# A change to a kernel

A Trainium2 kernel in Tile. Each change is traced through the code before it is run; then its result is given, and at the end why.

## The inputs

From the reference program:

~~~python
D_MODEL = 1024
BATCH = 1
SEQ = 256
DEPTH = 2
D_MIX = D_MODEL
HEAD_DIM = 64
RWKV_WIDTH = D_MIX // 2
RWKV_HEADS = RWKV_WIDTH // HEAD_DIM
MOBA_WIDTH = D_MIX - RWKV_WIDTH
MOBA_HEADS = MOBA_WIDTH // HEAD_DIM
DECAY_LORA = 64
ICLR_LORA = 64
GATE_LORA = 128
RWKV_PROJ = 3 * RWKV_WIDTH + DECAY_LORA + ICLR_LORA + GATE_LORA
MOBA_PROJ = 3 * MOBA_WIDTH
D_PROJ = RWKV_PROJ + MOBA_PROJ
LNX_EPS = 64e-5
MOBA_BLOCK = 256
MOBA_TOPK = 3
MOBA_Q_CHUNK = 16
REL_BUCKETS = 32
REL_MAX_DISTANCE = 1024
MEM_LEN = 256
XATTN_HEADS = 4
XATTN_HEAD_DIM = D_MODEL // XATTN_HEADS
D_FF = ((8 * D_MODEL // 3 + 127) // 128) * 128
FFN_RES_WEIGHT = 0.5
NORM_EPS = 1e-6
kernel_name = "hybrid_rwkv7_moba_macaron"
_drawn_inputs = setup_inputs
def setup_inputs(seed: int = 0) -> dict:
    key = jax.random.key(seed)
    ks = iter(jax.random.split(key, 40))
    f32 = jnp.float32
    def nrm(shape, scale):
        return scale * jax.random.normal(next(ks), shape, f32)
    def dense(fan_in, fan_out):
        return nrm((DEPTH, fan_in, fan_out), fan_in ** -0.5)
    def gain(n):
        return 1.0 + nrm((DEPTH, n), 0.02)
    W = RWKV_WIDTH
    return {
        "x": nrm((BATCH, SEQ, D_MODEL), 1.0),
        "mem": nrm((BATCH, MEM_LEN, D_MODEL), 1.0),
        "rel_bias": nrm((MOBA_HEADS, REL_BUCKETS), 0.5),
        "final_norm_g": 1.0 + nrm((D_MODEL,), 0.02),
        "ffn1_norm_g": gain(D_MODEL),
        "ffn1_w_in": dense(D_MODEL, 2 * D_FF),
        "ffn1_w_out": dense(D_FF, D_MODEL),
        "mix_norm_g": gain(D_MODEL),
        "w_mix_in": dense(D_MODEL, D_PROJ),
        "w_mix_out": dense(D_MIX, D_MODEL),
        "rwkv_mu": jax.random.uniform(next(ks), (DEPTH, RWKV_PROJ), f32),
        "rwkv_w0": jnp.linspace(-6.0, -1.0, W, dtype=f32)[None, :] + nrm((DEPTH, W), 0.1),
        "rwkv_w_up": nrm((DEPTH, DECAY_LORA, W), 0.5 * DECAY_LORA ** -0.5),
        "rwkv_a0": nrm((DEPTH, W), 0.1),
        "rwkv_a_up": dense(ICLR_LORA, W),
        "rwkv_g_up": dense(GATE_LORA, W),
        "rwkv_k_k": 0.85 + nrm((DEPTH, W), 0.02),
        "rwkv_k_a": 1.0 + nrm((DEPTH, W), 0.02),
        "rwkv_r_k": nrm((DEPTH, RWKV_HEADS, HEAD_DIM), 0.1),
        "rwkv_ln_g": gain(W),
        "rwkv_ln_b": nrm((DEPTH, W), 0.02),
        "xattn_norm_g": gain(D_MODEL),
        "mem_norm_g": gain(D_MODEL),
        "xattn_w_q": dense(D_MODEL, D_MODEL),
        "xattn_w_kv": dense(D_MODEL, 2 * D_MODEL),
        "xattn_w_o": dense(D_MODEL, D_MODEL),
        "ffn2_norm_g": gain(D_MODEL),
        "ffn2_w_in": dense(D_MODEL, 2 * D_FF),
        "ffn2_w_out": dense(D_FF, D_MODEL),
    }
def setup_inputs(seed=0):
    import zlib
    import numpy as np
    out = dict(_drawn_inputs(seed))
    spreads = {}
    factors = {'final_norm_g': 3.007,
     'ffn1_norm_g': 4.018,
     'rwkv_w_up': 2.992,
     'rwkv_a0': 2.693,
     'rwkv_k_k': 8.0,
     'rwkv_k_a': 4.998,
     'rwkv_ln_g': 5.605,
     'rwkv_ln_b': 5.243,
     'xattn_norm_g': 8.0,
     'mem_norm_g': 8.0,
     'ffn2_norm_g': 5.361}
    for name, (base, spread) in spreads.items():
        noise = np.random.default_rng([zlib.crc32(name.encode()), seed]).standard_normal(out[name].shape)
        drawn = base * np.exp(spread * noise) if base else spread * noise
        out[name] = jnp.asarray(drawn.astype(out[name].dtype))
    for name, factor in factors.items():
        out[name] = (out[name] * factor).astype(out[name].dtype)
    return out
~~~

## The kernel

This version passes the check below. Parts that the changes do not touch are left out, as marked.

~~~python
import math
from functools import partial
from itertools import islice
from contextlib import ExitStack, nullcontext
import concourse.bass as bass
import concourse.tile as tile
from concourse import mybir
FT = mybir.dt.float32
FR = mybir.dt.float32r
I32 = mybir.dt.int32
AF = mybir.ActivationFunctionType
OP = mybir.AluOpType
AX = mybir.AxisListType
D = 1024
S = 256
L = 2
DFF = 2816
NB = DFF // 256
KT = D // 128
CH = 64
NCH = S // CH
NORM_EPS = 1e-6
LNX_EPS = 64e-5
DECAY_C = math.exp(-0.5)
NEG = -1e30
XA, XBB, XY = 1.3, 0.0, 1.2
XI, XM, XC, XG = 1.0, 2.6, 1.2, 1.0
SQ = 3
AF_, AO = (7, 5), (3, 3)
HN, HM = 2, ("square", "scaled")
CU = {"b": 1, "ffn": 1, "out": 1, "tail": 2, "a": 2, "q": 2, "qk": 1, "v": 1, "w": 1}
RS = -0.5 * (3.0 / 8.0) ** 3
WB = 5
HEAP = {"e": 15, "xn": 4, "kv": 2, "sv": 2, "mo": 6, "ym": 2}
SMALL = {"k1": 6, "k2": 4, "k3": 2, "k4": 4, "n16": 4, "n8": 4, "n1": 6, "nr": 4}
BANKS = {"acc": 4, "tr": 2, "pm": 2}
G_FFN1, G_MIX, G_XA, G_MEM, G_FFN2 = 0, 8, 16, 24, 32
P_MU, P_W0, P_A0, P_KK, P_KA, P_RK, P_LNG, P_LNB = 40, 54, 58, 62, 66, 70, 74, 78
NPAR = 82
C_ID, C_MB, C_MK, C_BO, C_IND, C_SCAN, C_EYE, C_PAR = 0, 128, 256, 384, 512, 514, 770, 1026
NCON = 1028
def body(tc, ctx, I, out):
    nc = tc.nc
    cons = ctx.enter_context(tc.tile_pool(name="cons", bufs=1))
    wp = ctx.enter_context(tc.tile_pool(name="wp", bufs=1))
    hp = ctx.enter_context(tc.tile_pool(name="hp", bufs=1))
    sp = ctx.enter_context(tc.tile_pool(name="sp", bufs=1))
    ps = ctx.enter_context(tc.tile_pool(name="ps", bufs=1, space=bass.MemoryType.PSUM))
    dr = ctx.enter_context(tc.tile_pool(name="dr", bufs=1, space=bass.MemoryType.DRAM))
    V = nc.vector
    A = nc.scalar
    count = [0]
    loads = []
    marks, hold = {}, []
    def nm(p):
        count[0] += 1
        return f"{p}{count[0]}"
    def H(shape, dt=FT, name="h", tag="e"):
        return hp.tile(shape, dt, name=nm(name), tag=tag, bufs=HEAP[tag])
    def SM(shape, dt=FT, name="s", tag="sm"):
        return sp.tile(shape, dt, name=nm(name), tag=tag, bufs=SMALL.get(tag, 8))
    def BANK(tag):
        return ps.tile([128, 512], FT, name=nm(tag), tag=tag, bufs=BANKS[tag])
    def tt(out_, a, b, op):
        return V.tensor_tensor(out=out_, in0=a, in1=b, op=op)
    def stt(out_, a, s, b, op0, op1):
        V.scalar_tensor_tensor(out_, a, s, b, op0=op0, op1=op1)
    def copy(out_, in_, **k):
        return A.activation(out_, in_, AF.Copy, **k)
    def split(hi, lo, src):
        c = copy(hi, src)
        tt(lo, src, hi.bitcast(FT), OP.subtract)
        return c.ins
    def in_two(z):
        return z[:, 0:256], z[:, 256:512]
    def after(ins):
        return tc.issue_after(ins[0]) if ins else nullcontext()
    def mm(o, a, b, start=True, stop=True):
        nc.tensor.matmul(o, a, b, start=start, stop=stop, skip_group_check=True)
    def mm3(o, a, b, first, last):
        mm(o, a[0], b[0], first, False)
        mm(o, a[0], b[1], False, False)
        mm(o, a[1], b[0], False, last)
    def load(src, cuts, heap=False):
        raw = wp.tile([128, 2048], FT, name=nm("raw"), tag="raw", bufs=2)
        loads.append(nc.sync.dma_start(raw, src).ins)
        halves, pieces = [], []
        for i in range(2):
            if heap:
                hi, lo = (H([128, 1024], FR, "wb") for _ in range(2))
            else:
                hi, lo = (wp.tile([128, 1024], FR, name=nm(t), tag=t, bufs=WB) for t in ("whi", "wlo"))
# ... lines 93 to 98 left out
    def unit(src, cuts, heap=False, behind=()):
        halves, pieces = preload.pop() if preload else load(src, cuts, heap)
        with ExitStack() as st:
            if hold and hold.pop():
                for m in HM:
                    st.enter_context(tc.issue_after(marks[m]))
            for i, z in enumerate(pieces):
                with after(behind if 2 * i >= len(pieces) else []):
                    split(*z)
        return halves
    def rsqrt(v, n, tag):
        r = SM([128, n], name="rs", tag=tag)
        t = SM([128, n], name="rt", tag=tag)
        V.tensor_scalar(r.bitcast(I32), v.bitcast(I32), -0.5, float(0x5F3759DF), op0=OP.mult, op1=OP.add)
        def square():
            if n == 1:
                stt(t, r, v, r, OP.mult, OP.mult)
            else:
                tt(t, r, r, OP.mult)
                tt(t, t, v, OP.mult)
        square()
        stt(t, t, -10.0 / 3.0, t, OP.add, OP.mult)
        stt(r, t, 5.0, r, OP.add, OP.mult)
        square()
        stt(r, t, -3.0 * (8.0 / 3.0) ** 2, r, OP.add, OP.mult)
        return r
    x = [cons.tile([128, D], FT, name=f"x{t}") for t in range(2)]
    con = cons.tile([128, NCON], FT, name="con")
    par = cons.tile([128, L, NPAR], FT, name="par")
    nc.scalar.dma_start(par[:, 0, 0:8], I["params"][:, 0, 0:8])
    ident = con[:, C_ID:C_ID + 128]
    omu = cons.tile([128, L, 14], FT, name="omu")
    aux = cons.tile([128, L, 12], FT, name="aux")
    def constants(i):
        with tc.issue_after(loads[-1]):
            c = slice(128 + 225 * i, 353 + 225 * i)
            nc.sync.dma_start(con[:, c], I["consts"][:, c])
    def aux_params():
        with tc.issue_after(loads[-1]):
            nc.sync.dma_start(par[:, 0, 8:NPAR], I["params"][:, 0, 8:NPAR])
            nc.sync.dma_start(par[:, 1, :], I["params"][:, 1, :])
        V.tensor_scalar(omu, par[:, :, P_MU:P_MU + 14], -1.0, 1.0, op0=OP.mult, op1=OP.add)
        V.tensor_scalar(aux[:, :, 0:4], par[:, :, P_KK:P_KK + 4], -RS, None, op0=OP.mult)
        V.tensor_scalar(aux[:, :, 4:8], par[:, :, P_KA:P_KA + 4], -1.0, None, op0=OP.mult)
        V.tensor_scalar(aux[:, :, 8:12], par[:, :, P_LNG:P_LNG + 4], RS, None, op0=OP.mult)
    def norm_rows(xt):
        ss = SM([128, 2], name="ss", tag="n2")
        for n in range(2):
            junk = SM([128, 512], name="junk", tag="k2")
            marks["square"] = A.activation(junk, xt[:, n * 512:(n + 1) * 512], AF.Square, scale=1.0 / 32.0,
                                           accum_out=ss[:, n:n + 1]).ins
        v = SM([128, 1], name="v", tag="n1")
        V.tensor_scalar(v, ss[:, 0:1], ss[:, 1:2], NORM_EPS, op0=OP.add, op1=OP.add)
        return rsqrt(v, 1, "n1")
    def spread(rs):
        p = BANK("tr")
        for t, r in enumerate(rs):
            rb = SM([128, 128], name="rb", tag="k1")
            V.tensor_scalar(rb, r.to_broadcast([128, 128]), RS, None, op0=OP.mult)
            nc.tensor.transpose(p[:, t * 128:(t + 1) * 128], rb, ident)
        rT = H([128, S], name="rT", tag="mo")
        copy(rT, p[:, 0:S])
        return rT
    def norm_T(xt, t, put):
        r = norm_rows(xt)
        for n in range(2):
            xs = SM([128, 512], name="xs", tag="k2")
            marks["scaled"] = V.tensor_scalar(xs, xt[:, n * 512:(n + 1) * 512], r, RS, op0=OP.mult,
                                              op1=OP.mult).ins
            p = BANK("tr").rearrange("p (k t) -> p k t", k=4)
            for k in range(4):
                nc.tensor.transpose(p[:, k, :], xs[:, k * 128:(k + 1) * 128], ident)
            put(n, p)
    def XT(tag="xn"):
        return [H([128, 2, 2, S], FR, "xt", tag) for _ in range(4)]
    def tok(xT, k, t):
        return tuple(xT[k // 2][:, k % 2, i, t * 128:(t + 1) * 128] for i in range(2))
    def feat(xT, k):
        return tuple(xT[k // 2][:, k % 2, i, :] for i in range(2))
    def put_pair(xT, j, src):
        split(xT[j][:, :, 0, :], xT[j][:, :, 1, :], src)
    def normed(g):
        xT = []
        def do(t, pieces=()):
# ... lines 183 to 185 left out
            def put(n, p):
                for k in range(4):
                    kk = 4 * n + k
                    hi, lo = tok(xT, kk, t)
                    with after(last[-1:]):
                        c = copy(hi, p[:, k, :], scale=g[:, kk:kk + 1]).ins
                    stt(lo, p[:, k, :], g[:, kk:kk + 1], hi.bitcast(FT), OP.mult, OP.subtract)
                    if pieces:
                        with after([c]):
                            last.append(split(*pieces[kk]))
            norm_T(x[t], t, put)
            return last
        return xT, do
    def proj_b(xT, ws):
        ws = [tuple(a.rearrange("p (k n) -> p k n", k=2) for a in h) for h in ws]
        acc = []
        for t in range(2):
            acc.append(BANK("acc"))
            for k in range(KT):
                mm3(acc[t], tok(xT, k, t), tuple(a[:, k % 2, :] for a in ws[k // 2]),
                    k == 0, k == KT - 1)
            yield acc[t]
    ready = []
    def ahead(src, u):
        if u == 0:
            ready.clear()
        ready.extend(unit(src[u], CU["b"], True))
    def col_a(acc, xT, w):
        w = tuple(a.rearrange("p (k m) -> p k m", k=KT) for a in w)
        for k in range(KT):
            mm3(acc, tuple(a[:, k, :] for a in w), feat(xT, k), k == 0, k == KT - 1)
    def proj_a(xT, src, cuts):
        acc = BANK("acc").rearrange("p (c t) -> p c t", c=2)
        for c, w in enumerate(unit(src, cuts)):
            col_a(acc[:, c, :], xT, w)
        return acc
    def proj_out(lhs, src, nk, scale, post, following=None, split_tail=False):
        acc = [[BANK("acc") for _ in range(2)] for _ in range(2)]
        nu = nk // 2
        def do(w, k, t, n):
            mm3(acc[t][n], lhs(k, t), tuple(a[:, n * 512:(n + 1) * 512] for a in w),
                k == 0, k == nk - 1)
# ... lines 228 to 239 left out
        for t in range(2):
# ... lines 241 to 244 left out
            for n in range(2):
# ... lines 246 to 250 left out
                else:
                    tt(xs, acc[t][n], xs, OP.add)
            post(t)
            if t and following is not None:
                hold[:] = [1] * HN
            yield
    def run(gen):
        for _ in gen:
            pass
    def ffn(xT, w_in, w_out, post, following, early=None, first=None, scale=None):
        early = early or {}
        hT = [None] * (DFF // 256)
        def put_h(j, i, p):
            if hT[j] is None:
                hT[j] = H([128, 2, 2, S], FR, "hT")
            split(hT[j][:, i, 0, :], hT[j][:, i, 1, :], p)
        p = BANK("tr").rearrange("p (k t) -> p k t", k=2)
        for t, acc in enumerate(first or proj_b(xT, ready)):
            h = SM([128, 256], name="h", tag="k1")
            A.activation(h, acc[:, 0:256], AF.Silu, **({"scale": scale[0][t]} if scale else {}))
            tt(h, acc[:, 256:512], h, OP.mult)
            for k in range(2):
                nc.tensor.transpose(p[:, k, t * 128:(t + 1) * 128], h[:, k * 128:(k + 1) * 128], ident)
        hT[0] = H([128, 2, 2, S], FR, "hT")
        put_pair(hT, 0, p)
# ... lines 276 to 300 left out
        mems.extend(H([128, 4, S], name="memT", tag="sv") for _ in range(2))
# ... lines 302 to 323 left out
    def mem_load(l):
        if l == 0:
            return mems
        m = [H([128, 4, S], name="memT", tag="sv") for _ in range(2)]
        for n in range(2):
            nc.gpsimd.dma_start(m[n].rearrange("p c t -> p (c t)"), scr_mem[n])
        return m
    def mem_operand(m):
        mT = XT()
        for j in range(4):
            src = m[j // 2][:, 2 * (j % 2):2 * (j % 2) + 2, :]
            copy(mT[j][:, :, 0, :], src)
            marks["memory" if j else "first"] = tt(mT[j][:, :, 1, :], src, mT[j][:, :, 0, :].bitcast(FT), OP.subtract).ins
        return mT
    def xattn(l, xT, kTf, vx, post, following):
# ... lines 339 to 345 left out
        P_ = {}
        def scores(h):
            put_pair(qT, h, proj_a(xT, I["w_q"][l, h], CU["q"]))
            s = BANK("pm").rearrange("p (t m) -> p t m", t=2)
            for t in range(2):
                for k in range(2):
                    mm3(s[:, t, :], tok(qT, 2 * h + k, t), feat(kT, 2 * h + k), k == 0, k == 1)
            m = SM([128, 2], name="m", tag="n2")
            V.tensor_reduce(m, s, axis=AX.X, op=OP.max)
            V.tensor_scalar(m, m, -1.0 / 16.0, None, op0=OP.mult)
            e = SM([128, 2, S], name="e", tag="k2")
# ... lines 357 to 364 left out
        def mixv(h):
            e = P_[h]
            p = BANK("tr").rearrange("p (k t) -> p k t", k=2)
            for t in range(2):
                for k in range(2):
                    nc.tensor.transpose(p[:, k, t * 128:(t + 1) * 128],
                                        e[:, t, k * 128:(k + 1) * 128], ident)
            pT = tuple(SM([128, 2, S], FR, name="pT", tag="k2") for _ in range(2))
            split(pT[0], pT[1], p)
            o = BANK("pm").rearrange("p (c t) -> p c t", c=2)
            for c in range(2):
                for k in range(2):
# ... lines 377 to 382 left out
        for h in range(4):
            scores(h)
            if h:
                mixv(h - 1)
        og = proj_out(lambda k, t: tok(oT, k, t), I["w_o"][l], KT, None, post, following)
        next(og)
        mixv(3)
        run(og)
    scr_t = dr.tile([8, 384], FT, name="scr_t")
    scr_b = dr.tile([128, 8 * 384], FT, name="scr_b")
    table = []
    def bias_load():
        oh = SM([32, S], name="oh", tag="k2")
        rel = SM([32, 8], name="rel", tag="n16")
        table.extend((rel, oh))
        with tc.issue_after(loads[-1]):
            nc.sync.dma_start(oh, I["onehot"])
            nc.sync.dma_start(rel, I["rel_t"])
    def moba_bias():
        rel, oh = table
        u = SM([8, 384], name="u", tag="k2")
        V.memset(u[:, 256:384], NEG)
        p = BANK("pm")
        mm(p[0:8, 0:S], rel, oh)
        copy(u[:, 0:S], p[0:8, 0:S], scale=8.0)
        nc.gpsimd.dma_start(scr_t, u)
    def bias_copies(i):
        t = scr_t[:, :]
        with tc.issue_after(loads[-1]):
            nc.gpsimd.dma_start(scr_b[16 * i:16 * i + 16],
                                bass.AP(tensor=t.tensor, offset=t.offset, ap=[[0, 16], [1, 8 * 384]]))
    def moba(qT, kT, v, yT):
        scr = scr_b[:, :]
        cols = (slice(0, 128), slice(128, 384))
        probs, pTs = {}, {}
        def load_bias(p):
            if p < 4:
                bias[p] = SM([128, 2, S], name="bp", tag="k3")
                nc.gpsimd.dma_start(bias[p], bass.AP(
                    tensor=scr.tensor, offset=scr.offset + 2 * p * 384 + 127,
                    ap=[[8 * 384 - 1, 128], [384, 2], [1, S]]))
        bias = {}
        load_bias(0)
        yield 0.0
        def scores(p):
            load_bias(p + 1)
            s = [BANK("acc") for _ in range(2)]
            for t in range(2):
                for e in range(2):
                    r = half(e)
                    mm(s[e][:, cols[t]], qT[p // 2][r, p % 2, t * 128:(t + 1) * 128],
                       kT[p // 2][r, p % 2, 0:(t + 1) * 128])
            probs[p] = []
# ... lines 436 to 448 left out
        def turned(p):
            lg = probs.pop(p)
            q = [BANK("acc")[:, 0:384].rearrange("p (k t) -> p k t", k=3) for _ in range(2)]
            for e in range(2):
                for k in range(3):
                    nc.tensor.transpose(q[e][:, k, :], lg[e][:, k * 128:(k + 1) * 128], ident)
            pT = [SM([128, 3, 128], name="mpT", tag="k4") for _ in range(2)]
            for e in range(2):
                copy(pT[1 - e], q[1 - e])
            pTs[p] = pT
        def values(p):
            pT = pTs.pop(p)
            o = BANK("acc")
            for t in range(2):
                for k in range(t + 1):
                    for e in range(2):
                        h = 2 * p + e
                        mm(o[half(e), t * 128:(t + 1) * 128], v[k][:, h * 64:h * 64 + 64],
                           pT[e][:, t + k, :], k == 0, k == t)
            split(yT[0][:, p, :], yT[1][:, p, :], o[:, 0:S])
        scores(0)
        yield 1.0
        for p in range(4):
            if p < 3:
                scores(p + 1)
                yield 1.0
            turned(p)
            yield 0.7
            values(p)
            yield 1.0
    scr_mem = dr.tile([2, 128, D], FT, name="scr_mem")
    UA = cons.tile([128, 16, 32], FT, name="UA")
    nc.gpsimd.memset(UA, 0.0)
    def half(e):
        return slice(e * 64, e * 64 + 64)
    def rwkv(l, xT, yT):
        P = lambda c, p: par[:, l, c + p:c + p + 1]
        X = lambda c, p: aux[:, l, c + p:c + p + 1]
        f2 = lambda z: z.rearrange("p c t -> p (c t)")
        ch = lambda z: z.rearrange("p c (n t) -> p c n t", n=NCH)
        ups = H([128, 1024], name="ups")
        nc.gpsimd.dma_start(ups, I["ups"][l])
        def shifted(u, dst):
            acc = proj_a(xT, I["w_mixa"][l, u], CU["a"])
            for c in range(2):
                ct = 2 * u + c
                copy(dst[:, c, :], acc[:, c, :], scale=omu[:, l, ct:ct + 1])
                stt(dst[:, c, 1:S], acc[:, c, 0:S - 1], P(P_MU, ct), dst[:, c, 1:S], OP.mult, OP.add)
        wa = SM([128, 2, S], name="wa", tag="k2")
        shifted(0, wa)
        A.activation(wa[0:64, 0, :], wa[0:64, 0, :], AF.Tanh)
        A.activation(wa[:, 1, :], wa[:, 1, :], AF.Sigmoid)
        k, r, v = (H([128, 4, S], name="rkv") for _ in range(3))
        shifted(1, k[:, 0:2])
        sg, a, g, G1 = (H([128, 4, S], name=n) for n in ("sg", "a", "g", "G1"))
        low = [[BANK(tag).rearrange("p (c t) -> p c t", c=2) for _ in range(2)] for tag in ("pm", "tr")]
        for p in range(4):
            for which in range(2):
                rr = half(which)
                mm(low[p // 2][which][:, p % 2, :], ups[rr, p * 128:(p + 1) * 128], wa[rr, 0, :])
        for p in range(4):
            for which in range(2):
                A.activation((sg, a)[which][:, p, :], low[p // 2][which][:, p % 2, :], AF.Sigmoid,
                             bias=P((P_W0, P_A0)[which], p))
        for j in range(2):
            ac = BANK("acc").rearrange("p (c t) -> p c t", c=2)
            for c in range(2):
                p = 2 * j + c
                mm(ac[:, c, :], ups[:, 512 + p * 128:512 + (p + 1) * 128], wa[:, 1, :])
            for c in range(2):
                V.tensor_scalar(G1[:, 2 * j + c, :], ac[:, c, :], X(8, 2 * j + c), None, op0=OP.mult)
            copy(g[:, 2 * j:2 * j + 2, :], ac)
        shifted(2, k[:, 2:4])
        kk = H([128, 4, S], name="kk")
        sq = H([128, 4, S], name="sq")
        for p in range(4):
            V.tensor_scalar(kk[:, p, :], k[:, p, :], X(0, p), None, op0=OP.mult)
        A.activation(sq, kk, AF.Square, scale=1.0 / RS)
        Lc = H([128, 4, S], name="Lc")
        for p in range(4):
            V.tensor_tensor_scan(Lc[:, p, :], con[:, C_SCAN:C_SCAN + S], sg[:, p, :], 0.0,
                                 op0=OP.mult, op1=OP.add)
        G = H([128, 4, S], name="G")
        A.activation(G, Lc, AF.Exp, scale=-DECAY_C)
        Gi = H([128, 4, S], name="Gi")
        A.activation(Gi, Lc, AF.Exp, scale=DECAY_C)
        shifted(3, r[:, 0:2])
        pn = BANK("pm")
        for t in range(2):
            for p in range(4):
                mm(pn[:, t * 8 + 2 * p:t * 8 + 2 * p + 2], sq[:, p, t * 128:(t + 1) * 128],
                   con[:, C_IND:C_IND + 2])
        nv = SM([128, 16], name="nv", tag="n16")
        V.tensor_scalar(nv, pn[:, 0:16], 1e-24, None, op0=OP.max)
        rn = rsqrt(nv, 16, "n16")
        rb = H([128, 16, 64], name="rb")
        V.tensor_copy(rb, rn[:, :, None].to_broadcast([128, 16, 64]))
        km = H([128, 4, S], name="km")
        for p in range(4):
            A.activation(km[:, p, :], a[:, p, :], AF.Identity, bias=X(4, p), scale=P(P_KA, p))
        stt(f2(km), f2(km), 1.0, f2(k), OP.add, OP.mult)
        shifted(4, r[:, 2:4])
        for j in range(2):
            nb = BANK("tr").rearrange("p (c t) -> p c t", c=2)
            for c in range(2):
                for t in range(2):
                    s0 = t * 8 + 2 * (2 * j + c)
                    nc.tensor.transpose(nb[:, c, t * 128:(t + 1) * 128], rb[:, s0:s0 + 2, :], ident)
            tt(kk[:, 2 * j:2 * j + 2, :], nb, kk[:, 2 * j:2 * j + 2, :], OP.mult)
        stt(f2(a), f2(a), -1.0, f2(kk), OP.mult, OP.mult)
        shifted(5, v[:, 0:2])
        shifted(6, v[:, 2:4])
        pv = lambda z, cp: ch(z)[:, :, 2 * cp:2 * cp + 2, :].rearrange("p c n t -> p n c t")
        uc = lambda e: slice(e * 64, e * 64 + 64)
        dc = lambda e: slice((1 - e) * 64, (1 - e) * 64 + 64)
        BK = [H([128, 2, 4, 128], name="BK") for _ in range(2)]
        for cp in range(2):
            tt(BK[cp][:, :, :, 0:64], pv(a, cp), pv(Gi, cp), OP.mult)
            tt(BK[cp][:, :, :, 64:128], pv(km, cp), pv(Gi, cp), OP.mult)
        BV = km
        for p in range(4):
            stt(BV[:, p, :], r[:, p, :], P(P_RK, p), km[:, p, :], OP.mult, OP.mult)
        ZL = [[None, None] for _ in range(2)]
        for cp in range(2):
            two = lambda z: ch(z)[:, :, 2 * cp:2 * cp + 2, :]
            tt(two(kk)[:, :, :, 1:64], two(kk)[:, :, :, 1:64], two(G)[:, :, :, 0:63], OP.mult)
            tt(two(r), two(r), two(G), OP.mult)
            for e in range(2):
                hs = half(e)
                ZL[e][cp] = H([128, 2, 4, 128], name="ZL")
                copy(ZL[e][cp][hs, :, :, uc(e)], pv(kk, cp)[hs])
                copy(ZL[e][cp][hs, :, :, dc(e)], pv(r, cp)[hs])
        yield XA
        yield XBB
        XB = [H([128, 2, 4, 128], name="XB") for _ in range(2)]
        BT = [H([128, 2, 4, 128], name="BT") for _ in range(2)]
        quads = [slice(32 * b, 32 * b + 32) for b in range(4)]
        UD = SM([128, 16, 4, 4, 2], name="UD", tag="k2")
        pxs = [None] * NCH
        for c in range(NCH):
            cp, cc = divmod(c, 2)
            for d in range(2 if cc == 0 else 0):
                pxs[c + d] = [BANK(("pm", "tr")[d]).rearrange("p (c t) -> p c t", c=4) for _ in range(2)]
                for p in range(4):
                    for e in range(2):
                        hs = half(e)
                        for i in range(2):
                            mm(pxs[c + d][i][half(e ^ i), p, :], BK[cp][hs, d, p, half(i)], ZL[e][cp][hs, d, p, :])
            tt(XB[cp][:, cc], pxs[c][0], con[:, None, C_MB:C_MB + 128].to_broadcast([128, 4, 128]), OP.mult)
            for e in range(2):
                ho = half(1 - e)
                tt(ZL[e][cp][ho, cc], pxs[c][1][ho], con[ho, None, C_MK:C_MK + 128].to_broadcast([64, 4, 128]),
                   OP.mult)
            yield 2 * XY
            if cc:
                for b in range(4):
                    c0 = (b // 2) * 64 + (b % 2) * 32
                    z = XB[cp][quads[b], :, :, c0:c0 + 32]
                    copy(UD[quads[b], :, 2 * cp:2 * cp + 2].rearrange("p i n c b -> p (n c) b i"),
                         z.rearrange("p n c (b i) -> p (n c) b i", b=2))
                    r16 = slice(32 * b, 32 * b + 16)
                    nc.gpsimd.tensor_copy(UA[r16, cp * 8:cp * 8 + 8, 16:32],
                                          z[0:16, :, :, 16:32].rearrange("p n c t -> p (n c) t"))
        yield None
        UT = SM([128, 16, 2, 16], name="UT", tag="k2")
        V.transpose(UT.rearrange("p i b j -> p (i b j)"), UD.rearrange("p i n c b -> p (i n c b)"))
        both = SM([128, 512], name="both", tag="k2")
        ub, mb = (z.rearrange("p (a b) -> p a b", a=16) for z in in_two(both))
        ud, md = (z.rearrange("p (x r) -> p x r", x=2)[:, :, c:c + 128].rearrange(
            "p x (a b) -> p x a b", a=8)[:, :, :, c:c + 8] for z, c in ((both[:, 0:272], 0), (both[:, 240:512], 8)))
        par2 = [con[:, C_PAR + i:C_PAR + i + 1] for i in range(2)]
        ubT = ub.rearrange("p i j -> p j i")
        V.tensor_scalar(ubT, UT[:, :, 0, :], par2[0], None, op0=OP.mult)
        stt(ubT, UT[:, :, 1, :], par2[1], ubT, OP.mult, OP.add)
        nc.gpsimd.tensor_copy(mb, con[:, C_EYE:C_EYE + 256].rearrange("p (a b) -> p a b", a=16))
        for c in range(NCH):
            cp, cc = divmod(c, 2)
            pb = BANK(("tr", "pm")[cc]).rearrange("p (c t) -> p c t", c=4)
            for p in range(4):
                nc.tensor.transpose(pb[:, p, :], BK[cp][:, cc, p, :], ident)
            copy(BT[cp][:, cc, :, 0:64], pb[:, :, 0:64])
            for e in range(2):
                copy(BT[cp][half(1 - e), cc, :, 64:128], pb[half(e), :, 64:128])
        for i in range(6, -1, -1):
            n = 7 - i
            if n == 1:
                V.tensor_copy(md[:, :, 7, 6], ud[:, :, 6, 7])
                continue
            pr = SM([128, 2, n, n], name="pr", tag="k1")
            with after([marks["memory"]] if n == 2 else []):
                tt(pr, md[:, :, i + 1:8, i + 1:8],
                   ud[:, :, i, None, i + 1:8].to_broadcast([128, 2, n, n]), OP.mult)
            V.tensor_reduce(md[:, :, i + 1:8, i], pr, axis=AX.X, op=OP.add)
            yield 2 * XI
        lo, hi = slice(0, 8), slice(8, 16)
        pr = SM([128, 8, 8, 8], name="pr", tag="k2")
        um2 = SM([128, 8, 8], name="um2", tag="k1")
        tt(pr, mb[:, hi, None, hi].to_broadcast([128, 8, 8, 8]),
           ub[:, None, lo, hi].to_broadcast([128, 8, 8, 8]), OP.mult)
        V.tensor_reduce(um2, pr, axis=AX.X, op=OP.add)
        yield 2 * XI
        pr = SM([128, 8, 8, 8], name="pr", tag="k2")
        tt(pr, um2[:, :, None, :].to_broadcast([128, 8, 8, 8]),
           mb[:, lo, lo].rearrange("p l c -> p c l")[:, None, :, :].to_broadcast([128, 8, 8, 8]), OP.mult)
        V.tensor_reduce(mb[:, hi, lo], pr, axis=AX.X, op=OP.add)
        M, W2 = (SM([128, 16, 32], name=n, tag="k2") for n in ("M", "W2"))
        for z, zz in ((mb.rearrange("p a b -> p b a"), M), (mb, W2)):
            ex = SM([128, 16, 2, 16], name="ex", tag="k2")
            for b in range(2):
                V.tensor_scalar(ex[:, :, b, :], z, par2[b], None, op0=OP.mult)
            marks["inverse"] = V.transpose(zz.rearrange("p n (b i) -> p i n b", b=2), ex.rearrange("p i b j -> p (i b j)")).ins
        W = H([128, 16, 64], name="W")
        for e in range(2):
            nc.gpsimd.memset(W[e * 64 + 32:e * 64 + 64, :, 0:32], 0.0)
        SV = []
        pvt = []
        def values(c):
            if c >= NCH:
                return
            sv = H([128, 4, 2, 2, 64], name="SV", tag="sv")
            t, f = divmod(c, 2)
            if f == 0:
                pvt[:] = [BANK("tr").rearrange("p (c t) -> p c t", c=4)]
                for p in range(4):
                    nc.tensor.transpose(pvt[0][:, p, :], v[:, p, t * 128:(t + 1) * 128], ident)
            for e in range(2):
                copy(sv[half(1 - e), :, e, :, :],
                     pvt[0][half(f), :, None, e * 64:e * 64 + 64].to_broadcast([64, 4, 2, 64]))
            SV.append(sv)
        values(0)
        for e in range(2):
            nc.gpsimd.memset(SV[0][half(e), :, e, 0, :], 0.0)
        hq = [slice(e * 64, e * 64 + 32) for e in range(2)]
        hr = [slice(e * 64 + 32, e * 64 + 64) for e in range(2)]
        def inverse(cp):
            ix = slice(cp * 8, cp * 8 + 8)
            at = lambda i: cp * 8 + i
            T1, TB = (SM([128, 8, 32], name=n, tag="k1") for n in ("T1", "TB"))
            p1 = BANK("tr")[:, 0:256].rearrange("p (c t) -> p c t", c=8)
            for i in range(8):
                for q in quads:
                    mm(p1[q, i, :], UA[q, at(i), :], M[q, at(i), :])
            copy(T1, p1)
            yield XM
            p2, p3 = (z.rearrange("p (c t) -> p c t", c=8) for z in in_two(BANK("tr")))
            for i in range(8):
                for q in hq:
                    mm(p3[q, i, :], W2[q, at(i), :], T1[q, i, :])
            for q in hq:
                tt(M[q, ix, :], p3[q], M[q, ix, :], OP.add)
            yield XM / 2
            for i in range(8):
                for q in quads:
                    mm(p2[q, i, :], T1[q, i, :], W2[q, at(i), :])
            for z, c in ((hr, slice(32, 64)), (hq, slice(0, 32))):
                for q in z:
                    tt(W[q, ix, c], p2[q], W2[q, ix, :], OP.add)
            yield XM / 2
            p4 = BANK("tr")[:, 0:256].rearrange("p (c t) -> p c t", c=8)
            for i in range(8):
                for e in range(2):
                    mm(p4[hr[e], i, :], XB[cp][hq[e], i // 4, i % 4, e * 64 + 32:e * 64 + 64],
                       M[hq[e], at(i), :])
            for e in range(2):
                copy(TB[hr[e]], p4[hr[e]])
            yield XM
            p5 = BANK("tr")[:, 0:256].rearrange("p (c t) -> p c t", c=8)
            for i in range(8):
                for e in range(2):
                    mm(p5[hq[e], i, :], TB[hr[e], i, :], W[hr[e], at(i), 32:64])
            for e in range(2):
                copy(W[hq[e], ix, 32:64], p5[hq[e]])
# ... lines 721 to 724 left out
        for j in range(2):
            pb = BANK("pm").rearrange("p (c t) -> p c t", c=2)
            for c in range(2):
                mm(pb[:, c, :], con[:, C_BO:C_BO + 128], BV[:, 2 * j + c, :])
            tt(BV[:, 2 * j:2 * j + 2, :], pb, v[:, 2 * j:2 * j + 2, :], OP.mult)
        for p in range(4):
            stt(BV[:, p, :], BV[:, p, :], P(P_LNB, p), g[:, p, :], OP.add, OP.mult)
# ... lines 732 to 734 left out
        def chunk(c):
            cp, cc = divmod(c, 2)
            pz = BANK("pm").rearrange("p (c e t) -> p c e t", c=4, e=2)
            sv = SV[c]
            def from_state(part):
                for p in range(4):
                    for e in range(2):
                        o = half(e ^ part)
                        mm(pz[o, p, part, :], ZL[e][cp][:, cc, p, o], sv[:, p, e, 0, :], part == 0 and p == 0,
                           False)
            from_state(0)
            R = SM([128, 4, 64], name="R", tag="k1")
# ... lines 747 to 749 left out
            yield XC
            pa = BANK("pm").rearrange("p (s c t) -> p s c t", s=2, c=4)
            for p in range(4):
                for e in range(2):
                    mm(pa[half(e), 0, p, :], W[half(e), c * 4 + p, :], R[half(e), p, :])
            copy(sv[half(0), :, 0, 1, :], pa[half(0), 0])
            V.tensor_copy(sv[half(1), :, 1, 1, :], pa[half(1), 0])
            yield XC
            from_state(1)
            if c < NCH - 1:
                for p in range(4):
                    for e in range(2):
                        mm(pa[half(e), 1, p, :], BT[cp][:, cc, p, half(e)], sv[:, p, e, 1, :])
                ge = ch(G)[:, :, c, 63:64].to_broadcast([128, 4, 64])
                st = SM([128, 4, 64], name="st", tag="k1") if c else None
                for e in range(2):
                    hs = half(e)
# ... lines 767 to 810 left out
    def mix(l, xT, post):
# ... lines 812 to 832 left out
        def lhs(k, t):
            if k < 4:
                return tuple(a[:, k, t * 128:(t + 1) * 128] for a in ym)
            return tuple(a[:, k - 4, :] for a in yr[t])
        og = proj_out(lhs, I["w_mixo"][l], KT, None, post, split_tail=True)
        def pieces(xT, src, dst):
            acc = BANK("acc").rearrange("p (c t) -> p c t", c=2)
            for c, w in enumerate(unit(src, CU["qk"])):
                col_a(acc[:, c, :], xT, w)
                if c:
                    copy(dst, acc)
                yield 2.6
# ... lines 845 to 848 left out
        def early():
            for j in range(2):
                for i, z in enumerate((q, k)):
                    yield from pieces(xT, I["w_mixa"][l, 7 + 2 * i + j], z[j])
        def late(mT):
            kT.extend(H([128, 4, S], name="kT", tag="kv") for _ in range(2))
            for u in range(4):
                yield from pieces(mT, I["w_k"][l, u], kT[u // 2][:, 2 * (u % 2):2 * (u % 2) + 2, :])
        def others(mT):
            yield from v_block(mT, 0)
            ks = late(mT)
            yield from islice(ks, 4)
            for i, w in enumerate(att):
                yield w
                if i in (2, 5, 8, 10):
                    yield from islice(ks, 1)
            yield from ks
            for _ in islice(og, 2):
                yield 5.2
# ... lines 868 to 880 left out
        run(og)
        return kT, (v, lambda: run(v_block(mT, 1)))
    norms = [(l, g) for l in range(L) for g in (G_FFN1, G_MIX, G_XA, G_FFN2)]
    ops = [normed(par[:, l, g:g + 8]) for l, g in norms]
    def last(t):
        r = norm_rows(x[t])
        o = H([128, D], name="o")
        for n in range(2):
            s = slice(n * 512, (n + 1) * 512)
            tt(o[:, s], x[t][:, s], gf[:, s], OP.mult)
        for n in range(2):
            s = slice(n * 512, (n + 1) * 512)
            if n:
                copy(o[:, s], o[:, s], scale=r)
# ... lines 895 to 899 left out
    def start():
        warm, lut = (SM([128, 128], name=n, tag="k3") for n in ("warm", "lut"))
        V.memset(warm, 0.0)
        nc.gpsimd.memset(lut[:, 0:1], 0.0)
        A.activation(lut[:, 0:1], lut[:, 0:1], AF.Silu)
        pw = BANK("pm")
        for _ in range(8):
            mm(pw[:, 0:128], warm, warm)
        g = par[:, 0, G_FFN1:G_FFN1 + 8]
        first = []
# ... lines 910 to 916 left out
        raw = wp.tile([128, 2048], FT, name=nm("raw"), tag="raw", bufs=2)[:, 0:1536]
# ... lines 918 to 920 left out
        for t in range(2):
            nc.sync.dma_start(x[t], I["x"][t])
        nc.scalar.dma_start(con[:, C_ID:C_ID + 128], I["consts"][:, C_ID:C_ID + 128])
        acc = [BANK("acc") for _ in range(2)]
        for k in range(KT):
            if k % 2 == 0:
                w = [wp.tile([128, 2, 512], FR, name=nm(t), tag=t, bufs=WB) for t in ("whi", "wlo")]
# ... lines 928 to 933 left out
            for i, j in ((0, 0), (1, 0), (0, 1)):
                for t in range(2):
                    mm(acc[t], tok(xT0, k, t)[i], b[j], k == 0 and i + j == 0, k == KT - 1 and j == 1)
        r = [norm_rows(x[t]) for t in range(2)]
        rT = spread(r)
# ... lines 939 to 953 left out
    gf = None
    for l in range(L):
        xT = [o[0] for o in ops[4 * l:4 * l + 4]]
        post = [o[1] for o in ops[4 * l + 1:4 * l + 5]]
        ffn(xT[0] if l else xT0, I["w_f1i"][l], I["w_f1o"][l], post[0], I["w_mixb"][l],
            *(() if l else (early, first, scale)))
        kT, vx = mix(l, xT[1], post[1])
        xattn(l, xT[2], kT, vx, post[2], I["w_f2i"][l])
        if l == L - 1:
            gf = H([128, D], name="gf")
            nc.gpsimd.dma_start(gf, bass.AP(tensor=I["gfin"].tensor, offset=I["gfin"].offset,
                                            ap=[[0, 128], [1, D]]))
            V.tensor_scalar(gf, gf, RS, None, op0=OP.mult)
        ffn(xT[3], I["w_f2i"][l], I["w_f2o"][l], post[3], I["w_f1i"][l + 1] if l < L - 1 else None)
def _consts(np):
    c = np.zeros((128, NCON), np.float32)
    c[:, C_ID:C_ID + 128] = np.eye(128, dtype=np.float32)
    s, t = np.arange(64)[:, None], np.arange(64)[None, :]
    strict, incl = (s < t).astype(np.float32), (s <= t).astype(np.float32)
    even, odd = np.concatenate([strict, incl], 1), np.concatenate([incl, strict], 1)
    c[0:64, C_MB:C_MB + 128], c[64:128, C_MB:C_MB + 128] = even, odd
    c[0:64, C_MK:C_MK + 128], c[64:128, C_MK:C_MK + 128] = odd, even
    for e in range(2):
        c[e * 64:e * 64 + 64, C_BO + e * 64:C_BO + e * 64 + 64] = 1.0
        c[e * 64:e * 64 + 64, C_IND + e] = 1.0
    c[:, C_SCAN:C_SCAN + S] = (np.arange(S) % CH != 0).astype(np.float32)
    for e in range(2):
        c[e::2, C_PAR + e] = 1.0
    c[:, C_EYE:C_EYE + 256] = np.eye(16, dtype=np.float32).reshape(1, 256)
    return c
def _onehot(np):
    n = np.arange(255, -1, -1)
    nf = np.maximum(n, 1).astype(np.float32)
    large = 16 + (np.log(nf / np.float32(16)) / np.float32(math.log(64.0)) * np.float32(16)).astype(np.int32)
    b = np.where(n < 16, n, np.minimum(large, 31))
    return (np.arange(32)[:, None] == b[None, :]).astype(np.float32)
def _layout(np, z):
    z = {k: np.asarray(v) for k, v in z.items()}
    def k_rows(w, kt, n):
        l, k, _ = w.shape
        return np.ascontiguousarray(
            w.reshape(l, k // (128 * kt), kt, 128, n).transpose(0, 1, 3, 2, 4)).reshape(l, -1, 128, kt * n)
    def col_pairs(w):
        l, _, n = w.shape
        return np.ascontiguousarray(
            w.reshape(l, KT, 128, n // 256, 2, 128).transpose(0, 3, 2, 4, 1, 5)).reshape(l, n // 256, 128, 2048)
    def blocks(w):
        l, _, n = w.shape
        w = w.reshape(l, 2, 4, 128, n // 512, 512).transpose(0, 4, 1, 3, 2, 5)
        return np.ascontiguousarray(w).reshape(l, n // 256, 128, 2048)
    def gate_up(w):
        g, u = w[:, :, :DFF], w[:, :, DFF:]
        first = blocks(np.concatenate([g[:, :, :256], u[:, :, :256]], 2))
        rest = np.stack([g[:, :, 256:].reshape(L, D, -1, 128), u[:, :, 256:].reshape(L, D, -1, 128)], 3)
        return np.concatenate([first, col_pairs(rest.reshape(L, D, -1))], 1)
    def first_block(x, w):
        w = np.concatenate([w[:, :256], w[:, DFF:DFF + 256]], 1).reshape(KT, 128, 512).transpose(1, 0, 2)
        return np.ascontiguousarray(np.concatenate([w, x.reshape(S, KT, 128).transpose(2, 1, 0)], 2))
    wi = z["w_mix_in"]
    W = 512
# ... lines 1014 to 1019 left out
    def cols(a):
        return a.reshape(L, -1, 128).transpose(0, 2, 1)
    mu = z["rwkv_mu"]
    mu = np.concatenate([mu[:, 3 * W:], mu[:, W:2 * W], mu[:, 0:W], mu[:, 2 * W:3 * W]], 1)
# ... lines 1024 to 1028 left out
    return {
        "x": z["x"].reshape(2, 128, D),
        "first": first_block(z["x"], z["ffn1_w_in"][0]),
        "mem": z["mem"].reshape(2, 128, D),
        "memt": np.ascontiguousarray(z["mem"].reshape(S, KT, 128).transpose(2, 1, 0)),
        "rel_t": np.ascontiguousarray(z["rel_bias"].T),
        "gfin": z["final_norm_g"],
# ... lines 1036 to 1051 left out
def kernel(**inputs):
# ... lines 1053 to 1057 left out
    I = {k[3:-5]: nc.dram_tensor(k, a.shape, mybir.dt.from_np(a.dtype), kind="ExternalInput").ap()
         for k, a in arrays.items()}
    out = nc.dram_tensor("out_0_dram", (1, S, D), FT, kind="ExternalOutput").ap()
# ... lines 1061 to 1066 left out
~~~

## The check

Each version is built for the chip and then run in the instruction-level simulator with its race detector on. The run must end, and the outputs must be finite and agree with the reference within bounds. A version can fail by a data race, a semaphore race, a deadlock, NaN or inf, wrong values, a read of memory that it has not written, or a refusal by the build. The simulator fills memory that was never written with NaN and refuses most reads of bytes that still belong to an earlier tile. Tile gives a tile its slot at its first write; tiles of one tag take their slots in the order in which the code first writes them, while other ready work may be reordered; a deadlock over slots is found when the kernel is built.

## Change 1, to the kernel above

~~~diff
--- before.py
+++ after.py
@@ -37,8 +37,8 @@
 G_FFN1, G_MIX, G_XA, G_MEM, G_FFN2 = 0, 8, 16, 24, 32
 P_MU, P_W0, P_A0, P_KK, P_KA, P_RK, P_LNG, P_LNB = 40, 54, 58, 62, 66, 70, 74, 78
 NPAR = 82
-C_ID, C_MB, C_MK, C_BO, C_IND, C_SCAN, C_EYE, C_PAR = 0, 128, 256, 384, 512, 514, 770, 1026
-NCON = 1028
+C_ID, C_MB, C_MK, C_BO, C_IND, C_SCAN, C_HB, C_HM, C_PAR = 0, 128, 256, 384, 512, 640, 896, 1024, 1028
+NCON = 1030
 def body(tc, ctx, I, out):
     nc = tc.nc
     cons = ctx.enter_context(tc.tile_pool(name="cons", bufs=1))
@@ -131,7 +131,7 @@
     aux = cons.tile([128, L, 12], FT, name="aux")
     def constants(i):
         with tc.issue_after(loads[-1]):
-            c = slice(128 + 225 * i, 353 + 225 * i)
+            c = slice(128 + 226 * i, min(354 + 226 * i, NCON))
             nc.sync.dma_start(con[:, c], I["consts"][:, c])
     def aux_params():
         with tc.issue_after(loads[-1]):
@@ -486,6 +486,8 @@
         X = lambda c, p: aux[:, l, c + p:c + p + 1]
         f2 = lambda z: z.rearrange("p c t -> p (c t)")
         ch = lambda z: z.rearrange("p c (n t) -> p c n t", n=NCH)
+        pv = lambda z, cp: ch(z)[:, :, 2 * cp:2 * cp + 2, :].rearrange("p c n t -> p n c t")
+        quads = [slice(32 * b, 32 * b + 32) for b in range(4)]
         ups = H([128, 1024], name="ups")
         nc.gpsimd.dma_start(ups, I["ups"][l])
         def shifted(u, dst):
@@ -534,31 +536,29 @@
         A.activation(Gi, Lc, AF.Exp, scale=DECAY_C)
         shifted(3, r[:, 0:2])
         pn = BANK("pm")
-        for t in range(2):
-            for p in range(4):
-                mm(pn[:, t * 8 + 2 * p:t * 8 + 2 * p + 2], sq[:, p, t * 128:(t + 1) * 128],
-                   con[:, C_IND:C_IND + 2])
-        nv = SM([128, 16], name="nv", tag="n16")
-        V.tensor_scalar(nv, pn[:, 0:16], 1e-24, None, op0=OP.max)
-        rn = rsqrt(nv, 16, "n16")
-        rb = H([128, 16, 64], name="rb")
-        V.tensor_copy(rb, rn[:, :, None].to_broadcast([128, 16, 64]))
+        for p in range(4):
+            for n in range(NCH):
+                mm(pn[quads[n], 0:64], con[:, C_IND + 32 * p:C_IND + 32 * p + 32], sq[:, p, n * 64:n * 64 + 64],
+                   p == 0, p == 3)
+        nv = SM([128, 64], name="nv", tag="k1")
+        V.tensor_scalar(nv, pn[:, 0:64], 1e-24, None, op0=OP.max)
+        rn = rsqrt(nv, 64, "k1")
+        rh = SM([128, 4, 64], name="rh", tag="k1")
+        tt(rh, rn[:, None, :].to_broadcast([128, 4, 64]),
+           con[:, C_HM:C_HM + 4, None].to_broadcast([128, 4, 64]), OP.mult)
         km = H([128, 4, S], name="km")
         for p in range(4):
             A.activation(km[:, p, :], a[:, p, :], AF.Identity, bias=X(4, p), scale=P(P_KA, p))
         stt(f2(km), f2(km), 1.0, f2(k), OP.add, OP.mult)
         shifted(4, r[:, 2:4])
-        for j in range(2):
-            nb = BANK("tr").rearrange("p (c t) -> p c t", c=2)
-            for c in range(2):
-                for t in range(2):
-                    s0 = t * 8 + 2 * (2 * j + c)
-                    nc.tensor.transpose(nb[:, c, t * 128:(t + 1) * 128], rb[:, s0:s0 + 2, :], ident)
-            tt(kk[:, 2 * j:2 * j + 2, :], nb, kk[:, 2 * j:2 * j + 2, :], OP.mult)
+        nb = [BANK(("tr", "pm")[n % 2])[:, 0:256].rearrange("p (c t) -> p c t", c=4) for n in range(NCH)]
+        for n in range(NCH):
+            mm(nb[n], con[quads[n], C_HB:C_HB + 128], rh[quads[n]])
+        for n in range(NCH):
+            tt(ch(kk)[:, :, n, :], nb[n], ch(kk)[:, :, n, :], OP.mult)
         stt(f2(a), f2(a), -1.0, f2(kk), OP.mult, OP.mult)
         shifted(5, v[:, 0:2])
         shifted(6, v[:, 2:4])
-        pv = lambda z, cp: ch(z)[:, :, 2 * cp:2 * cp + 2, :].rearrange("p c n t -> p n c t")
         uc = lambda e: slice(e * 64, e * 64 + 64)
         dc = lambda e: slice((1 - e) * 64, (1 - e) * 64 + 64)
         BK = [H([128, 2, 4, 128], name="BK") for _ in range(2)]
@@ -582,7 +582,6 @@
         yield XBB
         XB = [H([128, 2, 4, 128], name="XB") for _ in range(2)]
         BT = [H([128, 2, 4, 128], name="BT") for _ in range(2)]
-        quads = [slice(32 * b, 32 * b + 32) for b in range(4)]
         UD = SM([128, 16, 4, 4, 2], name="UD", tag="k2")
         pxs = [None] * NCH
         for c in range(NCH):
@@ -620,7 +619,8 @@
         ubT = ub.rearrange("p i j -> p j i")
         V.tensor_scalar(ubT, UT[:, :, 0, :], par2[0], None, op0=OP.mult)
         stt(ubT, UT[:, :, 1, :], par2[1], ubT, OP.mult, OP.add)
-        nc.gpsimd.tensor_copy(mb, con[:, C_EYE:C_EYE + 256].rearrange("p (a b) -> p a b", a=16))
+        nc.gpsimd.memset(both[:, 256:512], 0.0)
+        nc.gpsimd.memset(both[:, 256:512:17], 1.0)
         for c in range(NCH):
             cp, cc = divmod(c, 2)
             pb = BANK(("tr", "pm")[cc]).rearrange("p (c t) -> p c t", c=4)
@@ -975,11 +975,13 @@
     c[0:64, C_MK:C_MK + 128], c[64:128, C_MK:C_MK + 128] = odd, even
     for e in range(2):
         c[e * 64:e * 64 + 64, C_BO + e * 64:C_BO + e * 64 + 64] = 1.0
-        c[e * 64:e * 64 + 64, C_IND + e] = 1.0
+        for p in range(4):
+            c[e * 64:e * 64 + 64, C_IND + 32 * p + 2 * p + e] = 1.0
+            c[2 * p + e::32, C_HB + e * 64:C_HB + e * 64 + 64] = 1.0
+            c[2 * p + e::32, C_HM + p] = 1.0
     c[:, C_SCAN:C_SCAN + S] = (np.arange(S) % CH != 0).astype(np.float32)
     for e in range(2):
         c[e::2, C_PAR + e] = 1.0
-    c[:, C_EYE:C_EYE + 256] = np.eye(16, dtype=np.float32).reshape(1, 256)
     return c
 def _onehot(np):
     n = np.arange(255, -1, -1)
~~~

### Trace

1. Hunks in order.
 - Column map: `C_IND` widens to 128 columns (512–640), `C_SCAN` 640–896, `C_HB` 896–1024, `C_HM` 1024–1028, `C_PAR` 1028–1030; `C_EYE` goes; `NCON` is 1030.
 - `constants(i)`: pieces of 226 columns, clipped at `NCON`.
 - `pv` and `quads` move to the top of `rwkv`.
 - Norm block: 16 matmuls into quadrants of `pn` (tag `pm`); `nv`, the `rsqrt` pair and `rh` in tag `k1`; `rb` (tag `e`) goes; four `nb` banks (`tr`, `pm`, `tr`, `pm`), four matmuls, four multiplies.
 - `mb`: two GpSimd memsets replace a copy from `con`.
 - `_consts`: new fills for `C_IND`, `C_HB`, `C_HM`.

2. Is every column of `con` loaded? i=0 takes 128–354, i=1 354–580, i=2 580–806, i=3 806–1030 (min of 1032 and 1030). The old pieces ended at 128+4·225 = 1028, so four calls served before and four suffice now. Columns 0–128 come from the scalar-queue DMA. The call sites lie in left-out lines; the passing version already needed i=3 for the end of `C_EYE` and for `C_PAR` in `rwkv`, but later in that function than `C_HB` is needed now. The name `early`, passed only to layer 0's first `ffn`, suggests the calls precede `mix`, though that is not printed. A small doubt remains.

3. Does `con` grow? 1028·4 = 4112 bytes and 1030·4 = 4120 bytes both round to 4128 at 32-byte padding. No growth.

4. First matmul group. `mm(pn[quads[n], 0:64], con[:, C_IND + 32*p: +32], sq[:, p, n*64: +64], p == 0, p == 3)`: lhsT [128,32], rhs [128,64], output [32,64]. p=0, n=0 writes partitions 0–31 with start; n=3 writes 96–127 with start; p=1, n=0 adds to 0–31; p=3, n=3 ends the last group. Can the start at n=1 wipe group n=0's bits, since four groups are open in one bank? The Trainium skill's PSUM page says a `first_mm` clears the bank only on the 32-partition quadrants that the matmul writes; M=32 is exactly one quadrant, so groups do not touch each other. That closes it.

5. Row or column tile clash in `pn`? All 16 use K=128, the same full set of rows, and differ only in column tile. The same page allows different column tiles to share a bank on disjoint partitions; the ban concerns row tiles. The start partition 96 is already an output position in `mm(p1[q, i, :], ...)` over `quads`.

6. Values in `pn`. In `_consts`, block p has ones at column 2p+e over half e. Row 32n+2p+e thus holds the sum of squares of head 2p+e for tokens 64n..64n+63; other blocks add zero to it. Rows 8–31 of each quadrant receive 0 from all-zero columns, so they are written. `nv` reads all 128 partitions × 64 columns: nothing is unwritten. `max` with 1e-24 makes idle rows 1e-24.

7. Does `rsqrt(nv, 64, "k1")` overflow on those rows? The seed is about 1e12; the square is about 1e24 times 1e-24, about 1. After `r = (t+5)·r`-style scaling r stays near 1e13 and its square near 1e26, below fp32's limit. Finite. The n != 1 branch applies as it did for 16.

8. Slots of `k1` (6 bufs): `nv`, `rs`, `rt`, `rh` are four live at once. Earlier holders such as `h` in `ffn` end at their transposes. `rh` is 256 floats, equal to `h` and `R`, so the slot size stays. No cycle: the last reader of `rh` is a matmul needing only `nb` banks. `n16` keeps `rel`.

9. `rh`: `rn[:, None, :]` broadcast times `con[:, C_HM:C_HM+4, None]`; both SBUF operands start at partition 0, so the different-quadrant hazard is absent. `C_HM+p` is 1 at rows 2p+e, 2p+e+32, and so on. Row 32n+j keeps its value only at p = j//2; idle rows give 1e13·0 = 0.

10. Second matmul: `mm(nb[n], con[quads[n], C_HB: +128], rh[quads[n]])`, K=32, M=128, N=4·64=256. Output row m in half e sums rows of parity e at slot p, which is just row 2p+e: rn of head 2p+e at its token. `nb[n]` [128,4,64] multiplies `ch(kk)[:, :, n, :]`, tokens 64n..64n+63. n=0 and n=3 both agree. The scale factor RS is still carried by `X(0, p)` and `sq`, unchanged.

11. These four use different row tiles (0, 32, 64, 96). Could two share a bank? Tags alternate `tr`, `pm`, `tr`, `pm`, with two bufs each, so four distinct banks. The PSUM page's warning on row tiles sharing a bank is met. `nb[1]` or `nb[3]` may reuse `pn`'s bank, but only after `nv` has read it, on which `rh` depends anyway.

12. Can all four banks be free before any multiply? `low` took all four and is released by the Sigmoid activations; `pn` by `nv`. `shifted(4)` uses `acc`. No yield occurs before `XA`, so no other generator holds `pm` or `tr` in the printed code here. No hang.

13. The multiply has one PSUM input (`nb[n]`) and one SBUF input, and writes exactly its own input region; legal and in place. `stt(f2(a), ...)` then reads the whole of `kk` with tracked dependences.

14. Removing `rb` frees one `e` allocation; the remaining order of `e` tiles is unchanged, so waits on that tag only loosen.

15. Identity in `mb`: `both[:, 256:512]` zeroed, then `256:512:17` set to 1. Indices 256, 273, ..., 511: sixteen elements at 17k, the diagonal of a 16×16 block. Are the memsets ordered? Both run on GpSimd over the same partitions, where each core writes only its own 16 partitions, and Tile tracks the overlap. The readers `md` (offsets 256+16a, and 392 for x=1) come later in the code and receive waits. Whether a stepped slice builds is the one syntax not used elsewhere in the print; element steps along a partition are ordinary access patterns.

16. `pv` and `quads` depend only on `ch` and constants, so moving them is neutral. The only printed reader of `C_EYE` is replaced, and `C_IND` is read only in the new loop.

17. Weighing: no fault follows from the printed lines. The riskiest new access is the four row-tiled matmuls into `nb`, closed by `BANK(("tr", "pm")[n % 2])` with two bufs per tag. Residual doubt lies in the stepped memset and the unseen calls of `constants`. The forecast is that it will pass.

Verdict before the run: it passes the check (chance of passing: 86 in 100).

### Result

The version passed the check. It also gave the right result on a Trainium2 chip.

## Why change 1 passed

A near version failed with a data race:

~~~text
PsumBankConflict: PSUM bank conflict (core 0): PE WRITE(tr429_2498) and the earlier PE WRITE(tr429_2498) both use PSUM bank 7, partitions 0-31, and nothing orders them: the earlier instruction is PE instruction #1302 and engine PE is only synchronized with PE instructions through #1253. PSUM collision: two Tensor Engine matmuls from different row tiles (stationary operands at SBUF partitions 0 and 32, tiling mode 32x128) write the same PSUM bank quadrant (partitions 0-127 and 0-127) without ordering. The PE array runs different row tiles of one tiling mode concurrently; on trn2 this is NRT error 1004 (PSUM_COLLISION) at 4 or more fp32 columns per matmul and silently wrong sums at 1-2 columns [cut]
~~~

From that version to this one:

~~~diff
--- before.py
+++ after.py
@@ -132,5 +132,5 @@
     def constants(i):
         with tc.issue_after(loads[-1]):
-            c = slice(128 + 225 * i, 353 + 225 * i)
+            c = slice(128 + 226 * i, min(354 + 226 * i, NCON))
             nc.sync.dma_start(con[:, c], I["consts"][:, c])
     def aux_params():
@@ -552,9 +552,9 @@
         stt(f2(km), f2(km), 1.0, f2(k), OP.add, OP.mult)
         shifted(4, r[:, 2:4])
-        nb = [BANK("tr").rearrange("p (n c t) -> p n c t", n=2, c=4) for _ in range(2)]
+        nb = [BANK(("tr", "pm")[n % 2])[:, 0:256].rearrange("p (c t) -> p c t", c=4) for n in range(NCH)]
         for n in range(NCH):
-            mm(nb[n // 2][:, n % 2], con[quads[n], C_HB:C_HB + 128], rh[quads[n]])
-        for cp in range(2):
-            tt(pv(kk, cp), nb[cp], pv(kk, cp), OP.mult)
+            mm(nb[n], con[quads[n], C_HB:C_HB + 128], rh[quads[n]])
+        for n in range(NCH):
+            tt(ch(kk)[:, :, n, :], nb[n], ch(kk)[:, :, n, :], OP.mult)
         stt(f2(a), f2(a), -1.0, f2(kk), OP.mult, OP.mult)
         shifted(5, v[:, 0:2])
~~~

The easiest place to break is the second matmul group, `mm(nb[n], con[quads[n], C_HB:C_HB + 128], rh[quads[n]])`. Its stationary operands start at SBUF partitions 0, 32, 64 and 96, so the four matmuls are four row tiles. Each has M=128 and writes all four partition quadrants of its bank.

The Trainium skill's PSUM page says different row tiles may not access one bank at the same time and leaves the synchronisation to software. The message states the same rule. Nothing orders these four on the tensor engine.

`BANK(("tr", "pm")[n % 2])` with `BANKS` giving two slots to each tag has a bank for each of them. A bank could be taken again only after its multiply, which follows its matmul, so no two of the four share a bank unordered.

The near version used two `tr` banks, writing `nb[n // 2][:, n % 2]`. n=0 and n=1 shared one bank, and so did n=2 and n=3. Its message reports row tiles at partitions 0 and 32, mode 32x128, in a `tr` tile. Those are the starts of `quads[0]` and `quads[1]`, so n=0 and n=1. Disjoint columns did not help.

The hunk in `constants` mends something else, which the message does not name: four pieces of 225 columns end at 1028, short of `C_PAR` at 1028–1030.

The first group is safe otherwise: it has K=128, and each n writes its own quadrant of `pn`.

The trace in hindsight. The forecast was right. Step 11 decided it, and steps 4 and 5 closed the other new group.

Step 7 is false in "its square near 1e26". For v=1e-24 the second square takes r of about 2.7e12, giving about 7e24; the final r, about -3.8e13, is not squared. It stays finite.

Step 8 is false in "four live at once": `rt` and `nv` are read for the last time inside `rsqrt`, before `rh` is written, so at most three are live.

Step 2's `early` inference rested on left-out calls. The pass settles that `con` was loaded in time, and that the stepped memset of step 15 builds.

To carry over. When a change splits a matmul into operands starting at different SBUF quadrants, check that unordered row tiles of one tiling mode do not write the same PSUM bank quadrant, since separate columns of it are not enough.
